# A change to a kernel

A Trainium2 kernel in raw Bass. Each change is traced through the code before it is run; then its result is given, and at the end why.

## The inputs

From the reference program:

~~~python
D_MODEL = 1024
BATCH = 1
SEQ = 512
DEPTH = 2
GRID_W = 64
CTX_LEN = 256
HEAD_DIM = 64
BLOCK = 128
WINDOW = 128
A_HEADS = 4
A_KV_HEADS = 2
B_HEADS = 4
B_KV_HEADS = 2
C_HEADS = 8
C_Q_RANK = 256
C_KV_RANK = 128
C_NOPE_DIM = 64
C_ROPE_DIM = 32
C_V_DIM = 64
D_MIX = (A_HEADS + B_HEADS) * HEAD_DIM + C_HEADS * C_V_DIM
D_FF = 4 * D_MODEL
ROPE_THETA = 10000.0
NORM_EPS = 1e-6
NEG_INF = -1e30
DEEPNORM_ALPHA = (2 * DEPTH) ** 0.25
DEEPNORM_BETA = (8 * DEPTH) ** -0.25
IN_SPLITS = (A_HEADS * HEAD_DIM, A_KV_HEADS * HEAD_DIM, A_KV_HEADS * HEAD_DIM,
             B_HEADS * HEAD_DIM, B_KV_HEADS * HEAD_DIM, B_KV_HEADS * HEAD_DIM,
             C_Q_RANK, C_KV_RANK, C_ROPE_DIM)
IN_OFFSETS = tuple(int(o) for o in np.cumsum(IN_SPLITS)[:-1])
D_IN = int(sum(IN_SPLITS))
F32 = jnp.float32
N_EVEN = (DEPTH + 1) // 2
N_ODD = DEPTH // 2
N_MOD = 6
ATT_WIDTH = D_MODEL // 2
HY_WIDTH = D_MODEL - ATT_WIDTH
ATT_V_DIM = 128
ATT_HEADS = ATT_WIDTH // ATT_V_DIM
def setup_inputs(seed=0):
    out = dict(first_inputs(seed))
    for name, value in second_inputs(seed + 1).items():
        if name != "x":
            out[name + "_2"] = value
    return out
def setup_inputs(seed=0):
    import zlib
    import numpy as np
    out = dict(_drawn_inputs(seed))
    spreads = {}
    factors = {'ctx': 7.382,
     'c_ctx': 2.763,
     'b_mod': 6.613,
     'sink_a': 64.0,
     'q_norm_b': 8.0,
     'k_norm_b': 8.0,
     'mla_q_norm': 8.0,
     'mla_kv_norm': 8.0,
     'w_uq': 5.301,
     'w_uk': 5.691,
     'norm1_g_2': 2.803,
     'mix_b_in_2': 4.504,
     'mix_b_out_2': 46.427,
     'lam_q1_2': 4.934,
     'lam_q2_2': 8.0,
     'lam_k2_2': 8.0,
     'subln_g_2': 21.622,
     'hy_conv_b_2': 8.0,
     'hy_pos_b1_2': 6.779,
     'hy_freq1_2': 8.0,
     'hy_pos_b2_2': 5.454,
     'hy_freq2_2': 8.0,
     'pool_scale_2': 28.977,
     'norm2_g_2': 6.854}
    for name, (base, spread) in spreads.items():
        noise = np.random.default_rng([zlib.crc32(name.encode()), seed]).standard_normal(out[name].shape)
        drawn = base * np.exp(spread * noise) if base else spread * noise
        out[name] = jnp.asarray(drawn.astype(out[name].dtype))
    for name, factor in factors.items():
        out[name] = (out[name] * factor).astype(out[name].dtype)
    return out
~~~

## The kernel

This version passes the check below. Parts that the changes do not touch are left out, as marked.

~~~python
from contextlib import ExitStack
from dataclasses import dataclass
import numpy as np
import concourse.bass as bass
from concourse import mybir
from concourse.alu_op_type import AluOpType as ALU
F32 = mybir.dt.float32
F32R = mybir.dt.float32r
ACT = mybir.ActivationFunctionType
AX = mybir.AxisListType
P = 128
NT = 512
NC = 256
T = NT + NC
NK = 8
# ... lines 16 to 23 left out
LAT = ((0, NT, 0),)
def columns():
    at, n = {}, 0
    def put(name, k):
        nonlocal n
        at[name] = n
# ... lines 30 to 47 left out
MATS = ("ident", "R64", "R32", "bones", "ones")
@dataclass
class Norm:
# ... lines 51 to 53 left out
    centered: bool
    at: object
    def n(self):
        return sum(r[1] for r in self.ranges)
# ... lines 58 to 60 left out
    def wait_ge(self, sem, value):
        if self.passed.get(sem.name, 0) < value:
            self.eng.wait_ge(sem, value)
            self.passed[sem.name] = value
class Signals:
# ... lines 66 to 72 left out
    def up(self, name, key=None, by=1):
        self.count[name] = self.count.get(name, 0) + by
        if key is not None:
            assert (name, key) not in self.value, (name, key)
            self.value[name, key] = self.count[name]
        self.newest[name.split("_")[0]] = (name, self.count[name])
        return self.sem(name), by
    def at(self, name, key):
        if (name, key) in self.value:
            return self.sem(name), self.value[name, key]
        return self.sem(name), (self.known["value"][name, key] if self.known else 0)
    def now(self, name):
        return self.sem(name), self.count.get(name, 0)
# ... lines 86 to 97 left out
        for key in known[0] if known else ():
# ... lines 99 to 101 left out
        before = self.order[-1] if self.order else None
# ... lines 103 to 110 left out
class Tiles:
    def __init__(self):
# ... lines 113 to 115 left out
        self.parts = [(L, part, k) for L in range(4) for part in range(6) for k in range(NK)]
        self.parts.reverse()
# ... lines 118 to 121 left out
    def tile(self, key, hold=0):
# ... lines 123 to 131 left out
    def fill(self, n, upto):
        while n and self.parts and self.parts[-1][0] <= upto:
            L, part, k = self.parts.pop()
            if k == 1:
                self.finish_part()
            self.mods["mod", L, part, k] = len(self.mods)
            self.mod_keys.append(("mod", L, part, k))
            self.mark(("mod", L, part, k))
# ... lines 140 to 145 stand in the diff
                if (L, part) in self.pending:
                    self.finish_part()
                else:
                    self.fill(1, L)
    def until(self, engine, name):
        at = self.come.get(engine, 0)
        self.come[engine] = max(at, self.place[name] + 1)
        return self.entries[at:self.place[name] + 1]
def mlp_order(t, name, L, upto):
    t.tile((name + "fc1", 0))
    t.tile((name + "fc1", 1), 1)
    for q in range(4):
        for m in range(NK):
# ... lines 159 to 161 left out
            if m % 4 != 3:
                t.fill(1, upto)
        t.need(L, 5)
        if q == 3 and upto < 4:
            t.need(upto, 1, 0)
        for m in range(NK):
            t.tile((name + "fc2", 8 * q + m))
            if m % 4 != 3:
                t.fill(1, upto)
    t.mark((name, "end"))
def first_order(t, l):
    name = f"l{l}"
    t.tile((name + "in", 3))
    t.tile((name + "in", 0), 1)
    for n, i in enumerate((3, 0, 4, 1, 5, 2)):
# ... lines 177 to 202 stand in the diff
    t = Tiles()
    t.need(0, 0, 1)
    t.mark("h0")
    first_order(t, 0)
    first_order(t, 1)
    for f in range(4):
        t.tile(("dft", f, 0))
    t.tile(("mixin", 0))
    t.tile(("mixin", 1), 1)
    for n in range(12):
# ... lines 213 to 232 stand in the diff
    for m in range(NK):
# ... lines 234 to 240 stand in the diff
    for q in range(2):
        t.tile(("pool", q))
    mlp_order(t, "s1", 3, 4)
    return t
def program(nc, din, out, known):
# ... lines 246 to 249 left out
    PEQ, ACTQ, DVEQ, POOLQ, SPQ = (Queue(e) for e in (pe, act, dve, pool, sp))
    up, at, now = sig.up, sig.at, sig.now
# ... lines 252 to 256 left out
    XT = [XTt[:, k, :] for k in range(NK)]
# ... lines 258 to 271 left out
    modt = [sb(ctx, [P, 48, 2]) for _ in range(2)]
# ... lines 273 to 277 left out
    ps = [Bank(f"ps{i}", BK[i][:, :], sig) for i in range(3)]
# ... lines 279 to 281 left out
    def mat(n):
        return mats[:, MATS.index(n), :]
# ... lines 284 to 295 left out
    def sp_tiles():
# ... lines 297 to 300 left out
        for _, _, key in sorted(tiles + mods, key=lambda x: x[0:2]):
# ... lines 302 to 317 left out
    def pe_tiles(upto):
        for key in seq.until("pe", upto):
            if key[0] == "mod":
                _, L, part, k = key
# ... lines 322 to 330 left out
            elif key[0] == "turn":
                _, L, part = key
# ... lines 333 to 335 left out
                for h in range(2):
                    ins = pe.transpose(b6.ap[:, P * h:P * h + P], growt[:, P * h:P * h + P], mat("ident"))
                ins.then_inc(*up("pe_turned", (L, part)))
    def act_tiles(upto):
        for key in seq.until("act", upto):
            if key[0] == "mod" and key[3] == NK - 1:
                L, part = key[1:3]
                if L or part:
                    ACTQ.wait_ge(*at("pe_turned", (L, part - 1) if part else (L - 1, 5)))
                ACTQ.wait_ge(*at("pe_mod", seq.mods[key]))
                act.activation(growt[:, :], b7.ap[:, 0:256], ACT.Copy).then_inc(*b7.freed(("mod", L, part), "act"))
            if key not in seq.index:
                continue
            i = seq.index[key]
            for a in range(seq.come.get("hi", 0), min(i + NS - seq.hold[key], len(seq.keys))):
                ACTQ.wait_ge(*at(f"tile_in{a % NR}", a))
                if a >= NS:
                    ACTQ.wait_ge(*at("pe_tile", a - NS))
                act.activation(whi[:, a % NS, :], raw[:, a % NR, :], ACT.Copy).then_inc(*up("act_whi", a))
                seq.come["hi"] = a + 1
    def dve_tiles(upto):
        for key in seq.until("dve", upto):
            if key in seq.index:
                i = seq.index[key]
                for a in range(seq.come.get("lo", 0), min(i + NS - seq.hold[key], len(seq.keys))):
                    DVEQ.wait_ge(*at(f"tile_in{a % NR}", a))
                    DVEQ.wait_ge(*at("act_whi", a))
                    dve.tensor_tensor(wlo[:, a % NR, :], raw[:, a % NR, :], whi[:, a % NS, :].bitcast(F32),
                                      ALU.subtract).then_inc(*up("dve_wlo", a))
                    seq.come["lo"] = a + 1
            elif key[0] == "mod" and key[1] % 2 == 0 and key[2:] == (0, 0):
                dve_condition(key[1] // 2)
            elif key[0] == "turn":
                _, L, part = key
                got = b6.ap[:, 0:256].rearrange("p (h j c) -> p j h c", h=2, j=4)
                bias = v(("b_mod", "ada_b")[L // 2] + str(L % 2), 8 * part, 8).rearrange("p (j h) -> p j h", h=2)
                dst = modt[L % 2][:, 8 * part:8 * part + 8, :].rearrange("p (j h) s -> p j h s", h=2)
                DVEQ.wait_ge(*at("pe_turned", (L, part)))
                for s in range(2):
                    dve.scalar_tensor_tensor(dst[:, :, :, s], got[:, :, :, s], 1.0 if part in (1, 4) else 0.0, bias,
                                             ALU.add, ALU.add).then_inc(*b6.freed(key, "dve"))
# ... lines 377 to 385 left out
    def wait_mod(Q, L, *parts):
        Q.wait_ge(*mod_at(L, max(parts)))
# ... lines 388 to 399 left out
    def dve_prologue():
        DVEQ.wait_ge(*at("act_own", "silu"))
        dve.tensor_scalar(sg, sg, 1.0, 1.0, ALU.add, ALU.mult).then_inc(*up("dve_own"))
        DVEQ.wait_ge(*now("dve_own"))
        dve.reciprocal(sg, sg).then_inc(*up("dve_own"))
        DVEQ.wait_ge(*now("dve_own"))
        dve.tensor_tensor(silu[:, :], sg, cs, ALU.mult).then_inc(*up("dve_own", "silu"))
# ... lines 407 to 417 left out
    def pe_dense(keys, Hh, Hl, hi_at, lo_at, ranges):
        both = []
        for key in keys:
            pe_tiles(key)
            turn[0] += 1
            acc_of[key] = acc = ps[turn[0] % 2]
            both.append((key, acc, *pe_weights(key)))
# ... lines 425 to 437 stand in the diff
        return at("pe_tile", seq.index[key])
    def dve_add_gated(key, k, L, part, ranges):
        acc, x = acc_of[key], XT[k]
        DVEQ.wait_ge(*made(key))
        for o, n, s in ranges:
            ins = dve.scalar_tensor_tensor(x[:, o:o + n], acc.ap[:, o:o + n], mcol(L, part, k, s), x[:, o:o + n],
                                           ALU.mult, ALU.add)
        ins.then_inc(*acc.freed(key, "dve"))
# ... lines 446 to 454 left out
    def act_make_h(tag, Hh, ranges, src, src_at, gcol, scol, update=None):
# ... lines 456 to 473 left out
    def pe_ones(src, ranges, start, stop, which="ones"):
        for o, n, _ in ranges:
            ins = pe.matmul(ps[2].ap[:, o:o + n], mat(which), src[:, o:o + n], start=start, stop=stop)
# ... lines 477 to 482 left out
    def dve_sharp_root(key, d, x, y, n):
# ... lines 484 to 486 left out
        DVEQ.wait_ge(*now("dve_own"))
        DVEQ.wait_ge(*ps[2].after(key))
        dve.tensor_tensor(y, x, y, ALU.mult).then_inc(*up("dve_own"))
        DVEQ.wait_ge(*now("dve_own"))
        dve.tensor_tensor(y, d, y, ALU.add).then_inc(*up("dve_own"))
        DVEQ.wait_ge(*now("dve_own"))
        dve.reciprocal(d, y).then_inc(*up("dve_root", key))
        DVEQ.wait_ge(*at("dve_root", key))
    def pe_shift(N, first_at):
        PEQ.wait_ge(*first_at)
        PEQ.wait_ge(*ps[2].claim(("shift", N.tag)))
        pe_ones(XT[0], N.ranges, True, True).then_inc(*up("pe_sum", ("shift", N.tag)))
    def pe_sums(N, pair):
# ... lines 500 to 505 left out
        ones = mat("ones")[:, 0:32]
        for o, m, _ in N.ranges:
            if N.centered:
                for k in ks:
                    row = 32 * (k % 2)
                    pe.matmul(ps[2].ap[row:row + 32, o:o + m], ones, XT[k][:, o:o + m], start=pair == 0, stop=pair == 3)
# ... lines 512 to 521 left out
    def pe_norm_step(N, m, first_at=None):
        if N.centered and m == 1:
            pe_shift(N, first_at)
        for pair in ({3: (0,), 5: (1,), 7: (2, 3)} if N.centered else {2: (0,), 4: (1,), 6: (2,), 7: (3,)}).get(m, ()):
            pe_sums(N, pair)
    def act_square(N, k):
# ... lines 528 to 531 left out
        act.activation(N.space[k % 3][:, 0:n], XT[k][:, 0:n], ACT.Square).then_inc(*up("act_square", (N.tag, k)))
    def act_norm_step(N, m):
        if N.centered and m == 1:
# ... lines 535 to 537 left out
        for k in ((), (), (0, 1, 2))[m] if N.centered and m < 3 else (m,):
            act_square(N, k)
    def dve_norm_step(N, m):
        n = N.n()
        if not N.centered or m == 0:
            return
        DVEQ.wait_ge(*ps[2].after(("shift", N.tag)))
        if m == 1:
            dve.tensor_tensor(XT[0][:, 0:n], XT[0][:, 0:n], N.space[3][:, 0:n],
                              ALU.subtract).then_inc(*up("dve_shifted", (N.tag, 0)))
        dve.tensor_tensor(XT[m][:, 0:n], XT[m][:, 0:n], N.space[3][:, 0:n], ALU.subtract).then_inc(*up("dve_own"))
        DVEQ.wait_ge(*now("dve_own"))
    def chunks(N):
        return [(c, slice(P * c, P * c + P)) for c in range(N.n() // P)]
    def scale_columns(N):
        c = N.n() // P
        both = scales[:, 0:2 * c].rearrange("p (c t) -> p t c", t=2)
        return both[:, 0, :], both[:, 1, :], *(scales[:, 12 + 6 * i:12 + 6 * i + c] for i in range(5))
    def spread(col):
        return bass.AP(col.tensor, col.offset, [list(col.ap[0]), [0, P]])
    def pe_picks(N):
        S, picks = N.space[3], v("sums_ln" if N.centered else "sums_rms", 0, 2)
        PEQ.wait_ge(*ps[2].after(("sums", N.tag)))
        PEQ.wait_ge(*b6.claim(("picked", N.tag)))
        for c, tokens in chunks(N):
            ins = pe.matmul(b6.ap[:, 2 * c:2 * c + 2], S[:, tokens], picks, start=True, stop=True)
        ins.then_inc(*up("pe_picked", N.tag))
    def pe_spread(N):
        *_, inverse, less = scale_columns(N)
        PEQ.wait_ge(*at("dve_scales", N.tag))
# ... lines 568 to 581 stand in the diff
        return b6.ap[:, P * c:P * c + P] if c < 4 else ps[2].ap[:, T + P * (c - 4):T + P * (c - 3)]
    def act_norm_end(N):
        n = N.n()
        ACTQ.wait_ge(*at("pe_sum", (N.tag, 3)))
        act.activation(N.space[3][:, 0:n], ps[2].ap[:, 0:n], ACT.Copy).then_inc(*ps[2].freed(("sums", N.tag), "act"))
        _, squares, _, variance, root, _, _ = scale_columns(N)
        if N.centered:
# ... lines 589 to 591 left out
        act.activation(root, variance if N.centered else squares, ACT.Sqrt, bias=epsc(EPS)).then_inc(*up("act_root", N.tag))
    def dve_norm_end(N):
        mean, squares, own, variance, root, inverse, less = scale_columns(N)
# ... lines 595 to 597 left out
        if N.centered:
            DVEQ.wait_ge(*b6.after(("picked", N.tag)))
            dve.tensor_tensor(own, mean, mean, ALU.mult).then_inc(*up("dve_own"))
            DVEQ.wait_ge(*now("dve_own"))
            dve.tensor_tensor(variance, squares, own, ALU.subtract).then_inc(*up("dve_variance", N.tag))
        DVEQ.wait_ge(*at("act_root", N.tag))
        if not N.centered:
            dve.reciprocal(inverse, root).then_inc(*up("dve_scales", N.tag))
            return
        dve.reciprocal(inverse, root).then_inc(*up("dve_own"))
        DVEQ.wait_ge(*now("dve_own"))
# ... lines 609 to 619 stand in the diff
            done = b6.freed(("spread", N.tag), "dve") if k == NK - 1 else up("dve_normed", (N.tag, k))
            dve.tensor_tensor(x[:, 0:NT], x[:, 0:NT], b6.ap, ALU.add).then_inc(*done)
        else:
            done = ps[2].freed(("spread", N.tag), "dve") if k == NK - 1 else up("dve_normed", (N.tag, k))
            dve.tensor_tensor(x[:, 0:NT], x[:, 0:NT], ps[2].ap[:, NT:1024], ALU.add).then_inc(*done)
    def normed_at(N, k):
        return spread_read_at(N) if k == NK - 1 else [at("dve_normed", (N.tag, k))]
    def dve_ln_columns(tag, L, n, sh, scl, g, b):
        wait_mod(DVEQ, L, scl, sh)
        for i in range(2 if n > NT else 1):
            m = modt[L % 2][:, 8 * scl:8 * scl + 8, i]
            gains, shifts = small[:, 8 * i:8 * i + 8], small[:, 16 + 8 * i:24 + 8 * i]
            dve.tensor_tensor(gains, m, v(g, 0, 8), ALU.mult).then_inc(*up("dve_own"))
            dve.tensor_tensor(shifts, m, v(b, 0, 8), ALU.mult).then_inc(*up("dve_own"))
            DVEQ.wait_ge(*now("dve_own"))
            dve.tensor_tensor(shifts, shifts, modt[L % 2][:, 8 * sh:8 * sh + 8, i], ALU.add).then_inc(*up("dve_own"))
        dve.tensor_scalar(small[:, 48:56], v(g, 0, 8), ALPHA, 1.0, ALU.mult, ALU.mult).then_inc(*up("dve_own"))
# ... lines 637 to 641 left out
    def ln_h(N, Hh, Hl):
        pe_picks(N)
        pe_spread(N)
# ... lines 645 to 649 left out
    def act_ln_h(N, Hh):
        act_norm_end(N)
        ACTQ.wait_ge(*at("dve_columns", N.tag))
        for k in range(NK):
# ... lines 654 to 657 left out
            for dst, name in ((Hh[:, k, :], "act_hhi"), (N.space[k % 3], "act_h")):
                for o, m, i in N.ranges:
                    ins = act.activation(dst[:, o:o + m], XT[k][:, o:o + m], ACT.Identity, scale=gain_col(k, i),
                                         bias=shift_col(k, i))
                ins.then_inc(*up(name, (N.tag, k)))
    def pool_ln_h(N, Hh, Hl):
# ... lines 664 to 669 left out
        for k in range(NK):
            x = XT[k][:, 0:n]
            pool.tensor_scalar(x, x, small[:, 48 + k:49 + k], small[:, 56 + k:57 + k], ALU.mult,
                               ALU.add).then_inc(*up("pool_x", (N.tag, k)))
    def updated_at(keys, tag, centered):
        def token(k):
            return at("dve_shifted", (tag, 0)) if centered and k == 0 else acc_of[keys[k]].after(keys[k])
        return token
    def mlp(L, name, htag, ranges, Hh, Hl, after, centered, columns=None, beside=None):
        n = sum(r[1] for r in ranges)
        keys = [fc2(name, 3, m) for m in range(NK)]
        with ExitStack() as s:
            Ah, Al = sb(s, [P, NK, n], F32R), sb(s, [P, NK, n], F32R)
            r1 = [sb(s, [P, n]) for _ in range(2)]
            r2 = [sb(s, [P, n]) for _ in range(2)]
            N = Norm(after, ranges, [sb(s, [P, n]) for _ in range(4)], centered, updated_at(keys, after, centered))
# ... lines 686 to 709 left out
    def act_mlp(L, name, n, Ah, r1, r2, N, beside):
        for q in range(4):
            for m in range(NK):
                key, e = fc1(name, q, m), 8 * q + m
                act_tiles((name, "evict", q, m) if e != 0 else fc1(name, 0, 1))
# ... lines 715 to 720 left out
            for m in range(NK):
                act_tiles(fc2(name, q, m))
# ... lines 723 to 725 left out
        act_tiles((name, "end"))
    def dve_mlp(L, name, htag, ranges, n, Ah, Al, r1, r2, N, columns, beside):
        for q in range(4):
            for m in range(NK):
                key, e = fc1(name, q, m), 8 * q + m
                dve_tiles((name, "evict", q, m) if e != 0 else fc1(name, 0, 1))
# ... lines 732 to 741 left out
            for m in range(NK):
                key = fc2(name, q, m)
                dve_tiles(key)
# ... lines 745 to 756 left out
        dve_tiles((name, "end"))
# ... lines 758 to 760 left out
    def regions_of(ap, regions):
        if all(n == regions[0][1] for _, n in regions):
            return [ap[:, 0:len(regions), 0:regions[0][1]]]
        return [ap[:, r, 0:n] for r, (_, n) in enumerate(regions)]
# ... lines 765 to 777 left out
    def pe_turn(tag, u, side, g, p):
        for r, (k0, m) in enumerate(g["regions"]):
            PEQ.wait_ge(*turns[r].claim((tag, u, side)))
            for b in range(m // P):
                ins = pe.transpose(turns[r].ap[:, P * b:P * b + P], p[:, r, P * b:P * b + P], mat("ident"))
# ... lines 783 to 791 left out
    def attend(tag, groups, every, Yh, Yl, operands_at):
        units = [(g, c) for g in groups for c in g["cs"]]
        n = len(units)
        with ExitStack() as s:
            Pb = [sb(s, [P, 2, 384]) for _ in range(4)]
            PT = [[sb(s, [P, 2, 3, P]) for _ in range(2)] for _ in range(2)]
# ... lines 798 to 831 left out
    def act_attend(tag, units, n, every, Pb, PT, Yh):
# ... lines 833 to 840 left out
        def exponentials(u, side):
# ... lines 842 to 846 left out
            parts = list(zip(regions_of(halves(ps[side]), g["regions"]), regions_of(p[:, :, :], g["regions"])))
            for i, (x, y) in enumerate(parts):
                ins = act.activation(y, x, ACT.Exp, bias=row[:, 7:8], accum_out=row[:, 3 + i:4 + i])
            ins.then_inc(*ps[side].freed((tag, u), "act"))
            if "sink" in g:
                i = 3 + len(parts)
# ... lines 853 to 858 left out
        for u in range(n + 2):
# ... lines 860 to 869 left out
            if u < n and u % every == every - 1:
                act_tiles((tag, u))
    def dve_attend(tag, units, n, every, PT, Yh, Yl):
        def maximum(u, side):
# ... lines 874 to 879 left out
            if "mask" in g:
                DVEQ.wait_ge(*at("rest_in", "alt"))
                dve.tensor_tensor(sv[:, 0, 0:384], sv[:, 0, 0:384], g["mask"](c), ALU.add).then_inc(*up("dve_own"))
                DVEQ.wait_ge(*now("dve_own"))
# ... lines 884 to 889 left out
            if not one:
                DVEQ.wait_ge(*now("dve_own"))
# ... lines 892 to 905 left out
        def inverse(u, side):
# ... lines 907 to 910 left out
            if "sink" in g:
                parts = len(regions_of(halves(ps[side]), g["regions"]))
                total = row[:, 6:7]
                DVEQ.wait_ge(*at("act_sink", (tag, u, side)))
                dve.tensor_reduce(total, row[:, 3:4 + parts], AX.X, ALU.add).then_inc(*up("dve_own"))
                DVEQ.wait_ge(*now("dve_own"))
# ... lines 917 to 946 left out
    def diff_attend(tag, qp, kx, Vd, Yh, Yl, operands_at):
# ... lines 948 to 951 left out
        with ExitStack() as s:
# ... lines 953 to 1043 left out
            def dve_diff():
# ... lines 1045 to 1056 left out
                def weights(u):
# ... lines 1058 to 1062 left out
                    DVEQ.wait_ge(*now("dve_own"))
                    dve.tensor_tensor(r1, r1, small[:, 34:35], ALU.mult).then_inc(*up("dve_own"))
                    DVEQ.wait_ge(*now("dve_own"))
# ... lines 1066 to 1115 left out
        Hh, Hl = sb(H_scope, [P, NK, T], F32R), sb(H_scope, [P, NK, T], F32R)
# ... lines 1117 to 1123 left out
    def pe_rotate(key, src, src_at, R):
# ... lines 1125 to 1127 left out
        pe.matmul(b6.ap, mat(R), src[:, 0:NT], start=True, stop=True).then_inc(*up("pe_rot", key))
    def dve_rotate(key, src, src_at, cos, sin, t1, t2, tabs_at):
# ... lines 1130 to 1133 left out
        dve.tensor_tensor(t1[:, 0:NT], src[:, 0:NT], cos, ALU.mult).then_inc(*up("dve_own"))
        DVEQ.wait_ge(*now("dve_own"))
        DVEQ.wait_ge(*b6.after(key))
    def pe_values_in(name, tiles, width, per, Hh, Hl):
        for bank in ps:
            PEQ.wait_ge(*bank.claim((name, "v")))
        for q, key in enumerate(tiles):
            pe_tiles(key)
            i, hi, lo = pe_weights(key)
# ... lines 1143 to 1153 left out
        Hh, Hl = scope["H"]
# ... lines 1155 to 1342 left out
    def expansion(l, half, scope, s):
# ... lines 1344 to 1353 left out
        parts = {"r": (512, 2, False), "q0": (0, 2, False), "q1": (256, 2, False), "k0": (768, 1, True),
# ... lines 1355 to 1357 left out
        def pe_part(p, i, hi, lo):
# ... lines 1359 to 1362 left out
            PEQ.wait_ge(*acc.claim(part_of(p)))
# ... lines 1364 to 1376 left out
        def pe_expand():
            pe_tiles(uv)
            i, hi, lo = pe_weights(uv)
# ... lines 1380 to 1390 left out
            i, hi, lo = pe_weights(uc)
# ... lines 1392 to 1400 left out
        def act_expand():
# ... lines 1402 to 1409 left out
            for p, (iskey, n, scale) in dict(q0=(False, nq, sc), q1=(False, nq, sc), k0=(True, T, 1.0),
                                             k1=(True, T, 1.0)).items():
                acc = acc_of[part_of(p)]
                ACTQ.wait_ge(*part_made(p))
                dst = (kc if iskey else qc)[0:64, 2 * int(p[1]) + 1, :]
                act.activation(dst, acc.ap[64:128, 0:n], ACT.Copy, scale=scale).then_inc(*acc.freed(part_of(p), "act"))
# ... lines 1416 to 1423 left out
        def dve_expand():
# ... lines 1425 to 1429 left out
            for p in ("q0", "q1"):
                acc = acc_of[part_of(p)]
                DVEQ.wait_ge(*part_made(p))
                dve.tensor_scalar(qc[0:64, 2 * int(p[1]), :], acc.ap[0:64, 0:nq], sc, 1.0, ALU.mult,
                                  ALU.mult).then_inc(*acc.freed(part_of(p), "dve"))
            dve_rotate((tag, "rot"), r, acc_of[part_of("r")].after(part_of("r")), COS32, SIN32, t1, t2, at("rest_in", "alt"))
            for p in ("k0", "k1"):
                acc = acc_of[part_of(p)]
                DVEQ.wait_ge(*part_made(p))
                dve.tensor_copy(kc[0:64, 2 * int(p[1]), :], acc.ap[0:64, 0:T]).then_inc(*acc.freed(part_of(p), "dve"))
            for j in range(4):
                rows = slice(32 * j, 32 * j + 32)
                dve.tensor_tensor(qc[64:96, j, 0:NT], t1[rows, 0:NT], t2[rows, 0:NT], ALU.add).then_inc(*up("dve_own"))
# ... lines 1443 to 1468 left out
        N = Norm(f"ln1{l}", qr, [sb(S3, [P, nq]) for _ in range(4)], True,
                 updated_at([(name + "out", m) for m in range(NK)], f"ln1{l}", True))
# ... lines 1471 to 1476 left out
        Hh, Hl = sb(S3, [P, NK, nq], F32R), sb(S3, [P, NK, nq], F32R)
# ... lines 1478 to 1484 left out
        N = mlp(l, name, f"ln1{l}", qr, Hh, Hl, f"ln2{l}", True, columns,
                (lambda s: hyena_filter(s, filt)) if l else None)
# ... lines 1487 to 1526 left out
    def dve_second_h(N, work, rng, ks):
        o, m, s = rng
        DVEQ.wait_ge(*at("pe_spread", N.tag))
        for k in ks:
            if k >= 2:
                DVEQ.wait_ge(*at("act_h", (h_tag(N, rng), k - 2)))
            elif s:
                DVEQ.wait_ge(*at("act_h", (N.tag, NK - 2 + k)))
            last = k == NK - 1 and rng is N.ranges[-1]
            done = ps[2].freed(("spread", N.tag), "dve") if last else up("dve_y", (h_tag(N, rng), k))
            dve.tensor_tensor(work[k % 2][:, 0:m], XT[k][:, o:o + m], ps[2].ap[:, o:o + m], ALU.mult).then_inc(*done)
    def act_second_h(N, L, which, work, Hh, rng, ks):
        o, m, s = rng
        tag, sh = h_tag(N, rng), 0 if which == 1 else 3
        ACTQ.wait_ge(*at("dve_columns", (L, f"norm{which}_g")))
        ACTQ.wait_ge(*mod_at(L, sh))
        for k in ks:
            ACTQ.wait_ge(*y_at(N, rng, k))
            act.activation(Hh[:, k, o:o + m], work[k % 2][:, 0:m], ACT.Identity, scale=gain_col(k, s),
                           bias=mcol(L, sh, k, s)).then_inc(*up("act_hhi", (tag, k)))
            if k >= 3:
                ACTQ.wait_ge(*at("pool_hlo", (tag, k - 3)))
            elif s:
                ACTQ.wait_ge(*at("pool_hlo", (N.tag, NK - 1)))
            act.activation(work[2 + k % 3][:, 0:m], work[k % 2][:, 0:m], ACT.Identity, scale=gain_col(k, s),
                           bias=mcol(L, sh, k, s)).then_inc(*up("act_h", (tag, k)))
# ... lines 1553 to 1560 left out
    def second_mlp(L, N, after, columns):
        with ExitStack() as S:
            Hh, Hl = sb(S, [P, NK, NT], F32R), sb(S, [P, NK, NT], F32R)
            with ExitStack() as s:
                work = [sb(s, [P, NT]) for _ in range(5)]
# ... lines 1566 to 1577 left out
    def hyena_filter(s, filt):
# ... lines 1579 to 1585 left out
        parts = ((hsh, hsl, ALU.add), (hdh, hdl, ALU.subtract))
# ... lines 1587 to 1592 left out
        def pe_filter(t):
# ... lines 1594 to 1607 left out
            elif t == 20:
                PEQ.wait_ge(*at("dve_lam", "products"))
                PEQ.wait_ge(*b6.claim(("hy", "lam")))
                pe.matmul(b6.ap[:, 0:2], mat("ones")[0:64, :], pr, start=True, stop=True).then_inc(*up("pe_hy", "lam"))
# ... lines 1612 to 1614 left out
        def act_half(tc, n):
            ACTQ.wait_ge(*at("pool_f", (tc, n)))
            act.activation(parts[n][0][:, tc, :], c[:, :], ACT.Copy).then_inc(*up("act_fhi", (tc, n)))
# ... lines 1618 to 1637 left out
        def dve_sine_argument(j, b, f):
# ... lines 1639 to 1644 left out
            dve.tensor_scalar(kk, arg, 1.0 / (2 * np.pi), MAGIC, ALU.mult, ALU.add).then_inc(*up("dve_own"))
            DVEQ.wait_ge(*now("dve_own"))
            dve.tensor_scalar(kk, kk, MAGIC, 1.0, ALU.subtract, ALU.mult).then_inc(*up("dve_own"))
            DVEQ.wait_ge(*now("dve_own"))
            for turn_ in PI2:
                dve.scalar_tensor_tensor(arg, kk, -turn_, arg, ALU.mult, ALU.add).then_inc(*up("dve_own"))
                DVEQ.wait_ge(*now("dve_own"))
# ... lines 1652 to 1657 left out
            dve.tensor_tensor(wide(a[:, :]), wide(ps[2].ap[:, 0:512]), dec[tc], ALU.mult).then_inc(*up("dve_own"))
# ... lines 1659 to 1667 left out
        def dve_filter(t):
# ... lines 1669 to 1680 left out
            elif t == 21:
                DVEQ.wait_ge(*b6.after(("hy", "lam")))
                dve.tensor_tensor(small[:, 34:35], small[:, 33:34], small[:, 32:33], ALU.subtract).then_inc(*up("dve_own"))
                DVEQ.wait_ge(*now("dve_own"))
# ... lines 1685 to 1699 left out
    def between_blocks(N, M, filt, Kc, Ks, work, Hh, Hl):
        hsh, hsl, hdh, hdl = filt
        lat, ctx2 = M.ranges
        def pe_transform(f):
            key = ("dft", f, 0)
            pe_tiles(key)
            i, hi, lo = pe_weights(key)
            acc = ps[f % 2]
            PEQ.wait_ge(*acc.claim(key))
# ... lines 1709 to 1786 left out
    def hyena_projections(x0, u, htag, Hh, Hl, pb, t):
# ... lines 1788 to 1805 left out
        def dve_hy():
            dve_tiles(("mixin", 1))
            for n in range(12):
# ... lines 1809 to 1813 left out
                DVEQ.wait_ge(*now("dve_own"))
                dve.scalar_tensor_tensor(dst, b[:, 1:NT + 1], v("cw", 12 + ch), dst, ALU.mult,
                                         ALU.add).then_inc(*up("dve_own"))
                DVEQ.wait_ge(*now("dve_own"))
# ... lines 1818 to 1833 left out
    def long_convolution(x0, u, Kc, Ks, uh, ul):
        Yh, Yl = uh, ul
        with ExitStack() as s:
# ... lines 1837 to 1842 left out
            def pe_conv():
                for tc in range(4):
                    acc = ps[tc % 2]
                    PEQ.wait_ge(*acc.claim(("hy", "u", tc)))
                    PEQ.wait_ge(*at("dve_u", 3))
                    for j in range(4):
                        ins = pe.transpose(acc.ap[:, P * j:P * j + P], u[:, j, P * tc:P * tc + P], mat("ident"))
                    ins.then_inc(*up("pe_hy", ("u", tc)))
                for f in range(4):
                    key = ("dft", f, 1)
                    pe_tiles(key)
                    i, hi, lo = pe_weights(key)
                    acc = ps[f % 2]
                    PEQ.wait_ge(*acc.claim(key))
                    for j in range(2):
                        for k in range(4):
                            PEQ.wait_ge(*at("act_uhi", k))
                            PEQ.wait_ge(*ps[k % 2].after(("hy", "u", k)))
                            for w_, h in ((hi, uh), (hi, ul), (lo, uh)):
                                ins = pe.matmul(acc.ap[:, 512 * j:512 * j + 512],
                                                w_[:, 512 * j + P * k:512 * j + P * k + P], h[:, k, :],
                                                start=k == 0 and w_ is hi and h is uh, stop=k == 3 and w_ is lo)
# ... lines 1865 to 1867 left out
                for n_, q in enumerate((0, 2, 1, 3)):
                    pe_tiles(("idft", q))
                    i, hi, lo = pe_weights(("idft", q))
# ... lines 1871 to 1873 left out
                    for j in range(4):
                        for k in range(2):
                            for w_, h in ((hi, Fh), (lo, Fh), (hi, Fl)):
                                ins = pe.matmul(banks[j], h[:, 2 * q + k, P * j:P * j + P], w_[:, 512 * k:512 * k + 512],
                                                start=n_ == 0 and k == 0 and w_ is hi and h is Fh,
                                                stop=n_ == 3 and k == 1 and h is Fl)
                    ins.then_inc(*up("pe_tile", i))
            def act_conv():
# ... lines 1882 to 1884 left out
                for f in range(4):
                    act_tiles(("dft", f, 1))
# ... lines 1887 to 1889 left out
                for q in (0, 2, 1, 3):
                    act_tiles(("idft", q))
# ... lines 1892 to 1894 left out
            def dve_conv():
# ... lines 1896 to 1899 left out
                for f in range(4):
                    key = ("dft", f, 1)
                    dve_tiles(key)
# ... lines 1903 to 1907 left out
                    dve.tensor_tensor(a, Uc, Kc[:, f, :], ALU.mult).then_inc(*up("dve_own"))
                    dve.tensor_tensor(b, Us, Ks[:, f, :], ALU.mult).then_inc(*up("dve_own"))
                    dve.tensor_tensor(c, Uc, Ks[:, f, :], ALU.mult).then_inc(*up("dve_own"))
                    dve.tensor_tensor(d, Us, Kc[:, f, :], ALU.mult).then_inc(*ps[f % 2].freed(key, "dve"))
                    DVEQ.wait_ge(*now("dve_own"))
                    DVEQ.wait_ge(*ps[f % 2].after(key))
                    if f == 0:
                        dve.tensor_copy(tmp[2][0:1, :], tmp[1][0:1, :]).then_inc(*up("dve_own"))
                        DVEQ.wait_ge(*now("dve_own"))
                        dve.memset(tmp[1][0:1, :], 0.0).then_inc(*up("dve_own"))
                        dve.memset(tmp[3][0:1, :], 0.0).then_inc(*up("dve_own"))
                        DVEQ.wait_ge(*now("dve_own"))
# ... lines 1920 to 1926 left out
                for q in (0, 2, 1, 3):
                    dve_tiles(("idft", q))
# ... lines 1929 to 1945 left out
    def diff_projections(Hh, Hl, htag, qp, kx, Vd):
        with ExitStack() as s:
            rb, (t1, t2) = ([sb(s, [P, NT]) for _ in range(2)] for _ in range(2))
# ... lines 1949 to 1953 left out
            def pe_qk():
                pe_dense([("mixin", 12)], Hh, Hl, *h_parts(htag), LAT)
                for i in range(13, 20):
                    pe_dense([("mixin", i)], Hh, Hl, *h_parts(htag + "c" * (i >= 16)), LAT if i < 16 else BOTH)
# ... lines 1958 to 1960 left out
            def act_qk():
                load("bv_in", [(bv[:, :], din["b_v"])])
                for i in range(12, 24):
                    act_tiles(("qk", "evict", i) if i < 20 else ("mixin", i))
            def dve_evict(i):
                acc, r = acc_of["mixin", i], rb[i % 2]
                dve_tiles(("qk", "evict", i))
# ... lines 1968 to 1970 left out
                if i < 16:
                    dve.tensor_scalar(r[:, :], acc.ap[:, 0:NT], v("b_q", i - 12), 0.125, ALU.add,
                                      ALU.mult).then_inc(*acc.freed(("mixin", i), "dve"))
                else:
                    dve.tensor_scalar(r[:, :], acc.ap[:, 0:NT], v("b_k", i - 16), 1.0, ALU.add,
                                      ALU.mult).then_inc(*up("dve_own"))
                    dve.tensor_scalar(kx[:, i - 16, NT:T], acc.ap[:, NT:T], v("b_k", i - 16), 1.0, ALU.add,
                                      ALU.mult).then_inc(*acc.freed(("mixin", i), "dve"))
# ... lines 1979 to 1983 left out
            def dve_qk():
# ... lines 1985 to 1989 left out
                for q in range(4):
                    dve_tiles(("mixin", 20 + q))
# ... lines 1992 to 1999 left out
    def mixer_layer(N, SF, filt):
        L = 2
        SF.close()
        S = ExitStack()
        with ExitStack() as here:
            pb, t = [sb(here, [P, NT + 2]) for _ in range(2)], sb(here, [P, NT])[:, :]
        qp, kx, Vd = sb(S, [P, 4, NT]), sb(S, [P, 4, T]), sb(S, [P, 6, 512])
        Kc, Ks = sb(S, [P, 4, 512]), sb(S, [P, 4, 512])
        with ExitStack() as here:
            M = Norm("h2", BOTH, [sb(here, [P, T]) for _ in range(4)], False, lambda k: at("act_x", (N.tag, k)))
        x0, u = sb(S, [P, 4, NT]), sb(S, [P, 4, NT])
        with ExitStack() as SH:
            Hh, Hl = sb(SH, [P, NK, T], F32R), sb(SH, [P, NK, T], F32R)
            with ExitStack() as s:
                work = [sb(s, [P, NT]) for _ in range(5)]
# ... lines 2015 to 2017 left out
            between_blocks(N, M, filt, Kc, Ks, work, Hh, Hl)
# ... lines 2019 to 2026 left out
        N = Norm("s0h", LAT, [sb(S, [P, NT]) for _ in range(4)], False, updated_at(keys, "s0h", False))
# ... lines 2028 to 2030 left out
    def mixer_output(L, Yah, Yal, Yhh, Yhl, N):
        def pe_mixout():
            for token in (at("act_hyhi", 3), at("dve_hylo", 3), at("act_yhi", ("diff", 3)), b6.after(("diff", "head", 3))):
                PEQ.wait_ge(*token)
            for m in range(NK):
# ... lines 2036 to 2038 left out
                acc_of[key] = acc = ps[turn[0] % 2]
                i, hi, lo = pe_weights(key)
                PEQ.wait_ge(*acc.claim(key))
                for k in range(NK):
                    xh, xl = ((Yah, Yal) if k < 4 else (Yhh, Yhl))
                    for n, (w, h) in enumerate(((hi, xh), (hi, xl), (lo, xh))):
                        ins = pe.matmul(acc.ap[:, 0:NT], w[:, P * k:P * k + P], h[:, k % 4, :], start=k == 0 and n == 0,
# ... lines 2046 to 2048 left out
        def act_mixout():
            act.activation(scales[:, 47:48], epsc(EPS), ACT.Sqrt).then_inc(*up("act_own"))
            for m in range(NK):
                act_tiles(("mixout", m))
                act_norm_step(N, m)
        def dve_mixout():
            dve_tiles("diff end")
            wait_mod(DVEQ, L, 2)
            dve.tensor_tensor(small[:, 24:32], modt[0][:, 16:24, 0], v("b_out", 0, 8), ALU.mult).then_inc(*up("dve_own"))
            DVEQ.wait_ge(*now("dve_own"))
            for m in range(NK):
                x = XT[m][:, 0:NT]
                dve.tensor_scalar(x, x, small[:, 24 + m:25 + m], 1.0, ALU.add, ALU.mult).then_inc(*up("dve_own"))
                DVEQ.wait_ge(*now("dve_own"))
                dve_tiles(("mixout", m))
                if m == 7:
                    dve_rms_gain(L, "norm2_g", 4)
                dve_add_gated(("mixout", m), m, L, 2, LAT)
# ... lines 2067 to 2069 left out
    def pool_layer(N):
        L = 3
        with ExitStack() as S:
            Hh, Hl = sb(S, [P, NK, NT], F32R), sb(S, [P, NK, NT], F32R)
            M = Norm("s1h", LAT, [sb(S, [P, NT]) for _ in range(4)], False,
                     lambda k: pooled_bank(k).after(("pool", k)))
            work = [sb(S, [P, NT]) for _ in range(5)]
            V = [sb(S, [P, 4, 256]) for _ in range(2)]
# ... lines 2078 to 2080 left out
            act_pool(L, N, M, Hh, work, V, bands)
            dve_pool(L, N, work, V)
            pool_second_h(N, work, Hh, Hl, LAT[0])
# ... lines 2084 to 2086 left out
    def pe_pool(N, M, Hh, Hl, V, bands):
        hh, hl = h_parts(N.tag)
        def products(g):
            pe_tiles("pool out")
            pe_tiles(("pool", g // 2))
            i, hi, lo = pe_weights(("pool", g // 2))
# ... lines 2093 to 2096 left out
            for c in range(4):
                for kk in range(2):
                    ws = slice(512 * (g % 2) + 256 * kk, 512 * (g % 2) + 256 * kk + 256)
                    for n, (h, w) in enumerate(((Hh, hi), (Hh, lo), (Hl, hi))):
                        ins = pe.matmul(ps[g % 2].ap[:, 256 * c:256 * c + 256], h[:, 2 * g + kk, P * c:P * c + P], w[:, ws],
                                        start=kk == 0 and n == 0, stop=kk == 1 and n == 2)
            ins.then_inc(*(up("pe_tile", i) if g % 2 else up("pe_pool", ("v", g))))
        def pooled(g):
            PEQ.wait_ge(*at("bands_in", 0))
            PEQ.wait_ge(*ps[g % 2].after(("pool v", g)))
            for m in range(2):
                k = 2 * g + m
                acc = pooled_bank(k)
                PEQ.wait_ge(*acc.claim(("pool", k)))
                for c in range(4):
                    first, seen, end = max(0, P * c - 8), P * c + 8 if c else 0, min(NT, P * c + 136)
                    for o, e in ((first, seen), (seen, end)):
                        if e > o:
                            ins = pe.matmul(acc.ap[:, o:e], V[g % 2][:, c, P * m:P * m + P],
# ... lines 2116 to 2119 left out
        pe_spread(N)
# ... lines 2121 to 2127 left out
    def act_pool(L, N, M, Hh, work, V, bands):
        def product(g):
            ACTQ.wait_ge(*product_made(g))
            if g >= 2:
                ACTQ.wait_ge(*at("pe_pool", ("y", 2 * g - 3)))
            act.activation(V[g % 2][:, 0:2, :], ps[g % 2].ap[:, 0:512].rearrange("p (c n) -> p c n", c=2),
                           ACT.Copy).then_inc(*ps[g % 2].freed(("pool v", g), "act"))
        load("bands_in", [(bands[:, :, :, :], din["bands"])])
# ... lines 2136 to 2147 stand in the diff
        product(3)
        for k in range(2, NK):
            act_norm_step(M, k)
    def dve_pool(L, N, work, V):
        def product(g):
            DVEQ.wait_ge(*product_made(g))
            if g >= 2:
                DVEQ.wait_ge(*at("pe_pool", ("y", 2 * g - 3)))
            dve.tensor_copy(V[g % 2][:, 2:4, :], ps[g % 2].ap[:, 512:1024].rearrange(
                "p (c n) -> p c n", c=2)).then_inc(*ps[g % 2].freed(("pool v", g), "dve"))
        def update(k):
            x = XT[k][:, 0:NT]
            DVEQ.wait_ge(*at("pe_pool", ("y", k)))
            dve.scalar_tensor_tensor(x, pooled_bank(k).ap, small[:, 24 + k:25 + k], x, ALU.mult,
                                     ALU.add).then_inc(*pooled_bank(k).freed(("pool", k), "dve"))
        dve_tiles("pool out")
        wait_mod(DVEQ, L, 2)
        dve.tensor_tensor(small[:, 24:32], modt[1][:, 16:24, 0], v("pool_scale", 0, 8),
# ... lines 2166 to 2178 stand in the diff
        product(3)
        for k in range(2, NK):
            update(k)
        dve_rms_gain(L, "norm2_g", 4)
    def first_h(scope):
        Hh, Hl = scope["H"]
        tmp = scope["cells"]
        def src(k):
            return XT[k]
# ... lines 2188 to 2194 left out
        act_tiles("h0")
        dve_tiles("h0")
        for Q in (ACTQ, POOLQ):
            Q.wait_ge(*mod_at(0, 1))
        act_make_h("h0", Hh, BOTH, src, src_at, gain, shift,
                   lambda k: act.activation(XT[k], XT[k], ACT.Copy, scale=ALPHA))
# ... lines 2201 to 2203 left out
    def final_norm(N):
        begin_stage()
        pe_picks(N)
        pe_spread(N)
        act_norm_end(N)
        dve_norm_end(N)
        DVEQ.wait_ge(*at("pe_spread", N.tag))
        for k in range(NK):
            x = XT[k][:, 0:NT]
# ... lines 2213 to 2223 left out
    N, SF, _ = first_layer(0, scope, "h0")
# ... lines 2225 to 2228 left out
    N = pool_layer(mixer_layer(*first_layer(1, scope, "ln20")))
# ... lines 2230 to 2248 left out
    for L in range(4):
# ... lines 2250 to 2255 left out
def constants():
# ... lines 2257 to 2288 left out
    for g, w in enumerate((2, 4, 8, 16)):
        lo, hi = np.maximum(t - w // 2, 0), np.minimum(t + w - w // 2, NT)
        full = ((t[:, None] >= lo) & (t[:, None] < hi)) / (hi - lo) - np.eye(NT)
# ... lines 2292 to 2304 left out
    C, S = np.cos(a), np.sin(a)
# ... lines 2306 to 2311 left out
def layout(i):
# ... lines 2313 to 2363 left out
    for L in range(4):
# ... lines 2365 to 2368 left out
    for l in range(2):
# ... lines 2370 to 2379 left out
        both = []
        for h in range(2):
            nope = [np.concatenate([96 * (4 * h + 2 * p + j) + r(64) for j in range(2)]) for p in range(2)]
            rope = np.concatenate([96 * (4 * h + j) + 64 + r(32) for j in range(4)])
            both.append(np.concatenate([tile(uq, x) for x in (*nope, rope)] + [uk[:, 256 * h:256 * h + 256]], 1))
        d[f"l{l}uc"] = stack(both)
# ... lines 2386 to 2415 left out
~~~

## The check

Each version is built for the chip and then run in the instruction-level simulator with its race detector on. The run must end, and the outputs must be finite and agree with the reference within bounds. A version can fail by a data race, a semaphore race, a deadlock, NaN or inf, wrong values, a read of memory that it has not written, or a refusal by the build. The simulator fills memory that was never written with NaN and refuses most reads of bytes that still belong to an earlier tile.

## Change 1, to the kernel above

~~~diff
--- before.py
+++ after.py
@@ -140,6 +140,9 @@
             if k == NK - 1:
                 self.pending.append((L, part))
             n -= 1
+    def whole(self, upto):
+        while self.parts and self.parts[-1][2]:
+            self.fill(1, upto)
     def need(self, L, *parts):
         for part in parts:
             while (L, part) not in self.finished:
@@ -177,26 +180,26 @@
         if n > 1:
             t.tile((name + "in", i))
         t.mark((name, "evict", i))
-        t.fill(1, l)
+        t.fill(1, l + 1)
     for i in (6, 7, 8, 9, 10, 11):
         t.tile((name + "in", i))
     units = 4 * (2 if l else 3) * 2
     for u in range(units):
-        t.fill(1, l)
+        t.fill(1, l + 1)
         t.mark((f"attAB{l}", u))
     for half in range(2):
         t.tile((name + "uv", half))
         t.tile((name + "uc", half))
         units = 2 * (2 if l else 3) * 2
         for u in range(1, units, 2):
-            t.fill(1, l)
+            t.fill(1, l + 1)
             t.mark((f"attC{l}{half}", u))
     t.need(l, 2)
     for m in range(NK):
         if m == 5:
             t.need(l, 4, 3)
         t.tile((name + "out", m))
-        t.fill(2, l)
+        t.fill(1 if l else 2, l + 1)
     t.mark((name, "ln1"))
     mlp_order(t, name, l, l + 1)
 def tile_order():
@@ -213,20 +216,21 @@
         if n > 1:
             t.tile(("mixin", n))
         t.mark(("hy", "evict", n))
-        t.fill(1, 2)
+        t.fill(1, 3)
     t.mark("hy in end")
     for n in range(12, 20):
         t.tile(("mixin", n))
         t.mark(("qk", "evict", n))
-        t.fill(1, 2)
+        t.fill(1, 3)
     for q in range(4):
         t.tile(("mixin", 20 + q))
+    t.whole(3)
     for f in range(4):
         t.tile(("dft", f, 1))
     for q in (0, 2, 1, 3):
         t.tile(("idft", q))
     for u in range(16):
-        t.fill(1, 2)
+        t.fill(1, 3)
         t.mark(("diff", u))
     t.need(2, 2)
     t.mark("diff end")
@@ -234,7 +238,7 @@
         if m == 5:
             t.need(2, 4, 3)
         t.tile(("mixout", m))
-        t.fill(1, 2)
+        t.fill(1, 3)
     mlp_order(t, "s0", 2, 3)
     t.need(3, 2, 4, 3)
     t.mark("pool out")
@@ -425,13 +429,15 @@
             PEQ.wait_ge(*acc.claim(key))
         for k in range(NK):
             PEQ.wait_ge(*hi_at(k))
-            PEQ.wait_ge(*lo_at(k))
             ws = slice(P * k, P * k + P)
             for key, acc, i, hi, lo in both:
-                for w, h in ((hi, Hh), (hi, Hl), (lo, Hh)):
+                for w in (hi, lo):
                     for o, m, _ in ranges:
-                        ins = pe.matmul(acc.ap[:, o:o + m], w[:, ws], h[:, k, o:o + m],
-                                        start=k == 0 and w is hi and h is Hh, stop=k == NK - 1 and w is lo)
+                        pe.matmul(acc.ap[:, o:o + m], w[:, ws], Hh[:, k, o:o + m], start=k == 0 and w is hi, stop=False)
+            PEQ.wait_ge(*lo_at(k))
+            for key, acc, i, hi, lo in both:
+                for o, m, _ in ranges:
+                    ins = pe.matmul(acc.ap[:, o:o + m], hi[:, ws], Hl[:, k, o:o + m], start=False, stop=k == NK - 1)
                 if k == NK - 1:
                     ins.then_inc(*up("pe_tile", i))
     def made(key):
@@ -568,14 +574,15 @@
         PEQ.wait_ge(*ps[2].claim(("spread", N.tag)))
         for c, tokens in chunks(N):
             ins = pe.matmul(ps[2].ap[:, tokens], spread(inverse[:, c:c + 1]), mat("ident"), start=True, stop=True)
-        if not N.centered:
-            ins.then_inc(*up("pe_spread", N.tag))
-            return
-        if N.n() > NT:
+        if N.centered and N.n() > NT:
             PEQ.wait_ge(*b6.claim(("spread", N.tag)))
-        for c, tokens in chunks(N):
-            ins = pe.matmul(less_of(N, c), spread(less[:, c:c + 1]), mat("ident"), start=True, stop=True)
+            for c in (4, 5):
+                ins = pe.matmul(less_of(N, c), spread(less[:, c:c + 1]), mat("ident"), start=True, stop=True)
         ins.then_inc(*up("pe_spread", N.tag))
+        if N.centered:
+            for c in range(4):
+                ins = pe.matmul(less_of(N, c), spread(less[:, c:c + 1]), mat("ident"), start=True, stop=True)
+            ins.then_inc(*up("pe_less", N.tag))
     def less_of(N, c):
         if N.n() == NT:
             return ps[2].ap[:, NT + P * c:NT + P * c + P]
@@ -609,11 +616,18 @@
         dve.scalar_tensor_tensor(less, mean, -1.0, inverse, ALU.mult, ALU.mult).then_inc(*up("dve_scales", N.tag))
     def spread_read_at(N):
         return [ps[2].after(("spread", N.tag))] + ([b6.after(("spread", N.tag))] if N.centered and N.n() > NT else [])
+    def dve_scaled(N, k):
+        x, n = XT[k], N.n()
+        DVEQ.wait_ge(*at("pe_spread", N.tag))
+        dve.tensor_tensor(x[:, 0:n], x[:, 0:n], ps[2].ap[:, 0:n], ALU.mult).then_inc(*up("dve_scaled", (N.tag, k)))
     def dve_normalize(N, k):
         x, n = XT[k], N.n()
-        DVEQ.wait_ge(*at("pe_spread", N.tag))
-        dve.tensor_tensor(x[:, 0:n], x[:, 0:n], ps[2].ap[:, 0:n], ALU.mult).then_inc(*up("dve_own"))
-        DVEQ.wait_ge(*now("dve_own"))
+        if k == 0:
+            dve_scaled(N, 0)
+        if k < NK - 1:
+            dve_scaled(N, k + 1)
+        DVEQ.wait_ge(*at("pe_less", N.tag))
+        DVEQ.wait_ge(*at("dve_scaled", (N.tag, k)))
         if n > NT:
             done = ps[2].freed(("spread", N.tag), "dve") if k == NK - 1 else up("dve_own")
             dve.tensor_tensor(x[:, NT:T], x[:, NT:T], ps[2].ap[:, T:1024], ALU.add).then_inc(*done)
@@ -2136,12 +2150,11 @@
         act_norm_end(N)
         act_tiles("pool out")
         act_tiles(("pool", 0))
-        act_second_h(N, L, 1, work, Hh, LAT[0], range(0, 4))
+        act_second_h(N, L, 1, work, Hh, LAT[0], range(0, 6))
+        act_tiles(("pool", 1))
         product(0)
-        act_tiles(("pool", 1))
-        act_second_h(N, L, 1, work, Hh, LAT[0], range(4, 6))
+        act_second_h(N, L, 1, work, Hh, LAT[0], range(6, NK))
         product(1)
-        act_second_h(N, L, 1, work, Hh, LAT[0], range(6, NK))
         product(2)
         act_norm_step(M, 0)
         act_norm_step(M, 1)
@@ -2166,13 +2179,12 @@
                           ALU.mult).then_inc(*up("dve_own", "pool gate"))
         dve_norm_end(N)
         dve_tiles(("pool", 0))
-        dve_second_h(N, work, LAT[0], range(0, 4))
+        dve_second_h(N, work, LAT[0], range(0, 6))
+        dve_tiles(("pool", 1))
         product(0)
-        dve_tiles(("pool", 1))
-        dve_second_h(N, work, LAT[0], range(4, 6))
-        product(1)
         dve_second_h(N, work, LAT[0], range(6, NK))
         DVEQ.wait_ge(*at("dve_own", "pool gate"))
+        product(1)
         product(2)
         update(0)
         update(1)
~~~

### Trace

1. The hunks, in order:
 - `whole(upto)` is new in the tile order.
 - `first_order` fills to `l + 1`, and its `out` loop fills one when l is 1.
 - The mixer fills to 3, with `whole(3)` before `("dft", f, 1)`. These touch b7, `growt`, b6 and `modt`.
 - `pe_dense` issues both Hh products, then waits `lo_at`, then issues the Hl product.
 - `pe_spread` splits its signal into `pe_spread` and `pe_less`, over ps[2] and b6.
 - `dve_scaled` is new, and `dve_normalize` scales one tile ahead.
 - ACT and DVE in the pool layer move `range(4, 6)` and the `("pool", 1)` tiles before `product(0)`, and `range(6, NK)` before `product(1)`.

2. Fill counts. There are 4*6*8 = 192 mod pieces, 48 per L. `need(0, 0, 1)` takes 16. Layer 0 then takes 6 + 24 + 12 = 42, so 32 finish L=0 and 10 enter L=1. The `out` loop takes 16, giving 26 of L=1, and the MLP takes the other 22. Layer 1 takes 6 + 16 + 8 + 8 = 38 of L=2, and its MLP takes 10. The mixer takes 12 + 8 = 20 of L=3, `whole` takes 4, diff takes 16 and mixout takes 8, which makes 48. No `need` is left unserved.

3. Can `whole` spin for ever? After 20 pieces `parts[-1]` is (3, 2, 4). `fill(1, 3)` pops while L <= 3, so k runs 4 to 7 and the next piece is (3, 3, 0). Its [2] is 0 and the loop ends.

4. `modt` has two tiles. L=1 pieces in layer 0 write `modt[1]`, which has no earlier layer. L=2 pieces in layer 1 write `modt[0]`. The last L=0 reader is the gate of `dve_add_gated`, on DVE, and DVE also writes `modt` in the `turn` branch, later and behind its own waits on `dve_own`. ACT's and POOL's h0 reads lie a whole layer back, behind data chains. L=3 pieces in the mixer write `modt[1]`, whose L=1 gate reads are finished. `act_second_h` reads `mcol(2, ...)` in `modt[0]`, which no L=4 overwrites. The accesses are disjoint.

5. Does a mod accumulation in b7 get cut by another user? In the old order the mixer carried no mods: L=2 was used up by the 48 fills of layer 1's MLP. The convolution now starts with (3, 2) whole. ACT copies b7 to `growt` and frees it at k = 7. The pending turn of (3, 2) comes when k == 1 of (3, 3) is popped, inside diff, from `growt` into b6. Diff's own bank use lies in left-out lines. Printed lines show `("diff", u)` marks, `b6.after(("diff", "head", 3))` and the claim protocol. Nothing printed contradicts sharing, but this part stays unproved.

6. `dve_condition(1)` now runs in layer 1's projections. L=1's last mod was issued in layer 0's MLP, so its earlier readers are behind it. Its body is left out. The mod and tile indices follow pop order and tile order, both unchanged, so the weight layout still matches.

7. `pe_dense`, key 0, range (0, 512). At k=0 `hi*Hh` has start True, `lo*Hh` has start False, then `hi*Hl` has start False. At k=7 the last is `hi*Hl` with stop True, and `ins` carries `pe_tile`. With BOTH, the second range (512, 256) is in the next bank and opens its own start. Two keys use ps[0] and ps[1], different banks, so no first flag clears another group. `pe_tile` follows all three products, and the Trainium skill says matmuls complete in program order, so freeing the weight slot is safe. Each Hl read still follows `lo_at(k)`, and each product appears once.

8. `pe_spread` with n = 512: four inverse matmuls go to ps[2] columns 0:512, the last one signals, then four `less` go to 512:1024. DVE's `dve_scaled` reads 0:512. Can PE and DVE meet in one bank? 512 fp32 is exactly 2 KiB, so these are different banks, which the Trainium skill (PSUM) says run clean.

9. n = 768: six inverse chunks fill 0:768. Then `for c in (4, 5)` writes 768:1024, in the second bank, before `pe_spread`. After that only b6 is written, while DVE reads ps[2] 0:768. b6 was claimed first. `less_of` agrees with the split. An uncentered norm returns no `pe_less`, and `ins` is still the last inverse chunk. `dve_second_h` needs only `pe_spread`.

10. `dve_normalize`. k=0 scales 0 and 1, waits `pe_less` and `dve_scaled(0)`, then adds. k=3 scales 4 and adds 3. k=7 scales nothing and adds 7. Each (tag, k) key is raised once, so the assert in `up` holds. The same-engine read after write is covered by the wait on `dve_scaled`. The freed signal for ps[2] sits on the k=7 add, after `dve_scaled(7)` issued in trip 6. XT[k + 1] is scaled before add k, but its square and sum readers ended before `pe_spread`. `less` is read by PE after `pe_spread`; the next writer of those columns follows later sums on the same PE queue.

11. Pool layer: can ACT block in `act_tiles(("pool", 1))`? With i its index, the loop reaches a = i + NS - 1 and waits `pe_tile` of i - 1, which is ("pool", 0), raised by `products(1)`. That needs Hh and Hl for k = 2, 3, and second_h 0..5 is already issued. A cycle arises only if PE runs `pooled(0)` before `products(1)`, because `pooled(0)` waits V from `product(0)`, now behind the tiles. The PE call order is left out.

12. The printed ACT and DVE orders bear on that. DVE does `product(2)` before `update(0)`. A strict products, pooled alternation would let `pooled(1)` stand before `products(2)`; if `pooled_bank` has two banks, its claim would need `update(0)` and the old kernel would hang. An order running products one group ahead fits: p0, p1, pooled 0, p2, pooled 1. Then p1 needs only h and ps[1], `pe_tile` rises, `product(0)` follows, pooled 0 runs and frees `product(2)`'s V.

13. DVE on that order: second_h 5 waits `act_h` 3, issued by ACT before its tiles. second_h 6 and 7 wait `act_h` 4 and 5, also before. `products(2)` needs `product(0)` done and k = 4, 5. `products(3)` needs `product(1)`. ACT's k = 6 waits `pool_hlo` 3. No cycle appears. The gate wait still precedes `update(0)`.

14. Weighing. The arithmetic, flags, banks and signals shown all close. The riskiest new access is the overlap of DVE's ps[2] read with PE's `less` writes, closed by `for c in (4, 5)` standing before the `pe_spread` increment. What stays open is the left-out PE pool order and diff's bank use with mods, either of which would hang the kernel. The forecast is a pass.

Verdict before the run: it passes the check (chance of passing: 72 in 100).

### Result

The version passed the check.

## Why change 1 passed

A near version deadlocked:

~~~text
DeadlockException: Deadlock detected!
simulate(): machine quiescent with 16 timeline(s) still parked — deadlock:
  Core 0: PE waits for ACT, ACT waits for PE.
  Core 0: PE is stuck at I-24677 (EventSemaphore, just before kernel.py:2115):
~~~

From that version to this one:

~~~diff
--- before.py
+++ after.py
@@ -2151,6 +2151,6 @@
         act_tiles("pool out")
         act_tiles(("pool", 0))
+        act_second_h(N, L, 1, work, Hh, LAT[0], range(0, 6))
         act_tiles(("pool", 1))
-        act_second_h(N, L, 1, work, Hh, LAT[0], range(0, 6))
         product(0)
         act_second_h(N, L, 1, work, Hh, LAT[0], range(6, NK))
@@ -2180,6 +2180,6 @@
         dve_norm_end(N)
         dve_tiles(("pool", 0))
+        dve_second_h(N, work, LAT[0], range(0, 6))
         dve_tiles(("pool", 1))
-        dve_second_h(N, work, LAT[0], range(0, 6))
         product(0)
         dve_second_h(N, work, LAT[0], range(6, NK))
~~~

The risky move is `act_tiles(("pool", 1))`. With hold 0 its loop `for a in range(..., min(i + NS - seq.hold[key], ...))` can reach i + NS - 1. There ACT waits `at("pe_tile", a - NS)`, the token of `("pool", 0)`. PE raises that only at the end of `products(1)`, through `up("pe_tile", i) if g % 2`, and `products(1)` reads h columns 2 and 3.

This version issues `act_second_h(..., range(0, 6))` first, so ACT's share of columns 0 to 5 is queued before that wait. DVE's matching `dve_second_h` also stands before its tiles, whose `act_whi` waits depend on ACT.

The near version puts the tiles first on both queues. ACT parks before producing any pool-layer h, and PE cannot finish the products. That fits "PE waits for ACT, ACT waits for PE". The message names no semaphores. By the hunk offsets, its place is likely the product matmul `ins = pe.matmul(ps[g % 2].ap[...], h[:, 2 * g + kk, ...])`, so PE is likely waiting for h.

The deciding rule comes from the code: an in-order queue must issue what a token's producer needs before waiting for that token. In the kernel before the change, `range(0, 4)` ahead of the tiles supplied columns 2 and 3.

On a chip. No chip run of this version is shown, and a pass in the simulator leaves that open.

The trace in hindsight. The forecast was right. Step 11 decided it: `pe_tile` of i - 1 comes from `products(1)`, which needs columns 2 and 3, already issued. Step 13 closed the ACT and DVE chain behind it. Step 14 then ranked the ps[2] overlap as riskiest and left the tile wait to an open doubt about PE order. Steps 5, 6 and 12 rested on left-out lines, and step 12's order was inferred. The passing run settles for the simulator that the real PE order and diff's bank use do not hang.

To carry over. When weight-tile conversion is moved relative to activation work on an in-order queue, find which product releases the slot it waits for, and check that every input of that product is issued before the wait.
